# A change to a kernel

A Trainium2 kernel in raw Bass. Each change is traced through the code before it is run; then its result is given, and at the end why.

## The inputs

From the reference program:

~~~python
D_MODEL = 1024
BATCH = 1
SEQ = 256
DEPTH = 2
DEC_BATCH = 8
DEC_SEQ = 1
PAST_LEN = 2048
PAGE_SIZE = 128
GDN_HEAD_DIM = 128
GDN_HEADS = D_MODEL // GDN_HEAD_DIM
GDN_DK = GDN_HEAD_DIM
GDN_DV = GDN_HEAD_DIM
GDN_CONV = 4
GDN_CHUNK = 64
GDN_QK_W = GDN_HEADS * GDN_DK
GDN_V_W = GDN_HEADS * GDN_DV
GDN_CONV_CH = 2 * GDN_QK_W + GDN_V_W
GDN_IN_COLS = GDN_CONV_CH + GDN_V_W + 2 * GDN_HEADS
SC_WIDTH = 3
D_FF = ((8 * D_MODEL // 3) + 255) // 256 * 256
N_EXPERTS = 8
TOP_K = 2
D_FF_EXPERT = 7 * D_MODEL // 2
N_EVEN_LAYERS = (DEPTH + 1) // 2
N_ODD_LAYERS = DEPTH // 2
ALPHA = (2.0 * DEPTH) ** 0.25
BETA_INIT = (8.0 * DEPTH) ** -0.25
LN_EPS = 1e-5
NORM_EPS = 1e-6
kernel_name = 'hybrid_gdn_shortconv_moe_step'
_drawn_inputs = setup_inputs
def setup_inputs(seed: int = 0) -> dict:
    key = jax.random.key(seed)
    ks = jax.random.split(key, 24)
    nrm = lambda k, shape, s: jax.random.normal(k, shape, jnp.float32) * s
    dt = jnp.exp(jax.random.uniform(ks[9], (N_EVEN_LAYERS, GDN_HEADS), jnp.float32,
                                    minval=math.log(1e-3), maxval=math.log(1e-1)))
    return {
        'x_prompt': nrm(ks[0], (BATCH, SEQ, D_MODEL), 1.0),
        'x_sample': nrm(ks[1], (DEC_BATCH, DEC_SEQ, D_MODEL), 1.0),
        'state_gdn_S': nrm(ks[2], (N_EVEN_LAYERS, DEC_BATCH, GDN_HEADS, GDN_DK, GDN_DV), 0.1),
        'state_gdn_conv': nrm(ks[3], (N_EVEN_LAYERS, DEC_BATCH, GDN_CONV - 1, GDN_CONV_CH), 1.0),
        'state_sconv': nrm(ks[4], (N_ODD_LAYERS, DEC_BATCH, SC_WIDTH - 1, D_MODEL), 1.0),
        'ln_g': 1.0 + nrm(ks[5], (DEPTH, 2, D_MODEL), 0.02),
        'ln_b': nrm(ks[6], (DEPTH, 2, D_MODEL), 0.02),
        'gdn_w_in': nrm(ks[7], (N_EVEN_LAYERS, D_MODEL, GDN_IN_COLS), D_MODEL ** -0.5),
        'gdn_conv_w': nrm(ks[8], (N_EVEN_LAYERS, GDN_CONV, GDN_CONV_CH), GDN_CONV ** -0.5),
        'gdn_a_log': jnp.log(jax.random.uniform(ks[10], (N_EVEN_LAYERS, GDN_HEADS), jnp.float32,
                                                minval=1.0, maxval=16.0)),
        'gdn_dt_bias': dt + jnp.log(-jnp.expm1(-dt)),
        'gdn_norm_w': 1.0 + nrm(ks[11], (N_EVEN_LAYERS, GDN_DV), 0.02),
        'gdn_w_out': nrm(ks[12], (N_EVEN_LAYERS, GDN_V_W, D_MODEL), GDN_V_W ** -0.5 * BETA_INIT),
        'sc_w_in': nrm(ks[13], (N_ODD_LAYERS, D_MODEL, 3 * D_MODEL), D_MODEL ** -0.5),
        'sc_conv_w': nrm(ks[14], (N_ODD_LAYERS, SC_WIDTH, D_MODEL), SC_WIDTH ** -0.5),
        'sc_w_out': nrm(ks[15], (N_ODD_LAYERS, D_MODEL, D_MODEL), D_MODEL ** -0.5 * BETA_INIT),
        'ffn_w_gu': nrm(ks[16], (N_EVEN_LAYERS, D_MODEL, 2 * D_FF), D_MODEL ** -0.5),
        'ffn_w_down': nrm(ks[17], (N_EVEN_LAYERS, D_FF, D_MODEL), D_FF ** -0.5 * BETA_INIT),
        'moe_w_router': nrm(ks[18], (N_ODD_LAYERS, D_MODEL, N_EXPERTS), D_MODEL ** -0.5),
        'moe_w_gu': nrm(ks[19], (N_ODD_LAYERS, N_EXPERTS, D_MODEL, 2 * D_FF_EXPERT), D_MODEL ** -0.5),
        'moe_w_down': nrm(ks[20], (N_ODD_LAYERS, N_EXPERTS, D_FF_EXPERT, D_MODEL),
                          D_FF_EXPERT ** -0.5 * BETA_INIT),
    }
def setup_inputs(seed=0):
    import zlib
    import numpy as np
    out = dict(_drawn_inputs(seed))
    spreads = {}
    factors = {'gdn_norm_w': 7.139}
    for name, (base, spread) in spreads.items():
        noise = np.random.default_rng([zlib.crc32(name.encode()), seed]).standard_normal(out[name].shape)
        drawn = base * np.exp(spread * noise) if base else spread * noise
        out[name] = __import__('jax').numpy.asarray(drawn.astype(out[name].dtype))
    for name, factor in factors.items():
        out[name] = (out[name] * factor).astype(out[name].dtype)
    return out
~~~

## The kernel

This version passes the check below. Parts that the changes do not touch are left out, as marked.

~~~python
import concourse.bass as bass
from concourse import mybir
from contextlib import ExitStack
import math
D = 1024
KT = D // 128
NP, NS = 256, 8
N = NP + NS
HEADS = 8
CH = 128
NCH = NP // CH
LEVELS = 7
TAPS = 4
QKV = 3 * D
QT = QKV // 128
SCW = 3
FF = 2816
FT = FF // 128
EX = 8
FE = 3584
ALPHA = 4.0 ** 0.25
LN_EPS, NORM_EPS = 1e-5, 1e-6
SLOT = 2048
RAW, SPLIT = 7, 3
UNITS = FE // 512
EXPERT_SLOTS = 6 * UNITS
CAP = 128
TILES = -(-N // CAP)
# ... lines 29 to 34 left out
MOE0 = SCO0 + D // 256
WORDS = 53184
class Steps:
    def __init__(self, engine, semaphore, base=0):
        self.engine, self.semaphore, self.base, self.count = engine, semaphore, base, 0
    def __call__(self, instruction):
        instruction.then_inc(self.semaphore, 1)
        self.count += 1
        return instruction
    def wait(self):
        self.engine.wait_ge(self.semaphore, self.base + self.count)
def hybrid_step(nc, x_prompt, x_sample, state_gdn_S, state_gdn_conv, state_sconv, ln_g, ln_b, gdn_w_in,
# ... lines 47 to 50 left out
    ALU = mybir.AluOpType
    ACT = mybir.ActivationFunctionType
    X = mybir.AxisListType.X
    with ExitStack() as ctx:
        base = -(-nc.sbuf_base // 32) * 32
        ctx.enter_context(nc.sbuf_tensor("arena", [128, WORDS], F32))
        cursor = [base]
        def place(name, shape, dtype=F32, at=None):
            size = 4 * math.prod(shape[1:])
            size += -size % 32
            offset = cursor[0] if at is None else at
            if at is None:
                cursor[0] += size
            assert offset + size <= base + WORDS * 4, (name, offset + size - base)
            return nc.alloc_sbuf_tensor_at(name, shape, dtype, offset=offset)
        def sem(name):
            return ctx.enter_context(nc.semaphore(name))
# ... lines 68 to 70 left out
        ident = place("ident", [128, 128])
# ... lines 72 to 75 left out
        vecs = place("vecs", [128, KT, 27])
# ... lines 77 to 89 left out
        region = cursor[0]
# ... lines 91 to 93 left out
        T = place("T", [128, NCH, HEADS, CH])
# ... lines 95 to 98 left out
        TT = place("TT", [128, NCH, HEADS, CH])
        DM = place("DM", [128, NCH, HEADS, CH])
        a_at = cursor[0]
        AT = place("AT", [128, NCH, HEADS, CH])
        u_at = cursor[0]
        U = place("U", [128, 4, TAPS - 1 + N])
# ... lines 105 to 130 left out
        S = place("S", [128, HEADS, 128], at=u_at)
        gate_rows = nc.dram_tensor("gate_rows", [2, HEADS, NP], F32).ap()
        delta_rows = nc.dram_tensor("delta_rows", [HEADS, NS, 128], F32).ap()
# ... lines 134 to 154 left out
        xn = place("xn", [128, 3, D], at=region)
        acc = place("acc", [128, 3, D], at=region + 12 * D)
# ... lines 157 to 164 left out
        JOBS = EX * TILES
# ... lines 166 to 172 left out
        before = place("before", [128, EX, EX], at=tab_at + 2016)
# ... lines 174 to 177 left out
        flag = place("flag", [128, 8], at=tab_at + 2400)
# ... lines 179 to 189 left out
        gbw = place("gbw", [128, KT, 2, EX], at=tab_at + 3200)
        sgb = place("sgb", [128, 2, EX], at=tab_at + 3712)
        nmr = place("nmr", [128, 3], at=tab_at + 3776)
        seat_i = place("seat_i", [128, CAP], I32, at=tab_at + 3808)
        seat = place("seat", [128, CAP], at=tab_at + 4320)
        onehot = place("onehot", [128, 3, CAP], at=region + 24 * D)
        xf = place("xf", [128, KT, CAP], at=region + 28 * D)
        vec2_g = place("vec2_g", [128, D], at=region + 52 * D)
        vec2_b = place("vec2_b", [128, D], at=region + 56 * D)
        vec_g = place("vec_g", [128, D], at=region + 66 * D)
        vec_b = place("vec_b", [128, D], at=region + 70 * D)
        xgh = place("xgh", [128, KT, CAP], F32R, at=xs_at)
        xgl = place("xgl", [128, KT, CAP], F32R, at=xs_at + 4 * D)
        rows_b = place("rows_b", [128, 3, D], at=base + 2 * 4 * SLOT)
        zeros = place("zeros", [128, 256], at=zeros_at)
        tok = nc.dram_tensor("tok", [JOBS + 2, CAP, D], F32).ap()
        tok_rows = tok.rearrange("j p d -> (j p) d")
        bank = [ctx.enter_context(nc.psum_tensor(f"bank{i}", [128, 512], F32)) for i in range(8)]
        def heads(b):
            return bank[b][:, :].rearrange("p (h i) -> p h i", h=4)
        raw_in = [sem(f"raw_in{i}") for i in range(RAW)]
# ... lines 211 to 247 left out
        sgb_psum, nmr_ready, onehot_ready, xf_ready = (
            sem("sgb_psum"), sem("nmr_ready"), sem("onehot_ready"), sem("xf_ready"))
        logit_psum, top_ready, ex_ready, sel_ready, rank_psum, tiles_ready, xn_psum, xn_ready = (
            sem("logit_psum"), sem("top_ready"), sem("ex_ready"), sem("sel_ready"), sem("rank_psum"),
            sem("tiles_ready"), sem("xn_psum"), sem("xn_ready"))
        rows_ready, zero_out, scattered, xrow_in, xg_psum, xgh_ready, xgl_ready, acc_ready = (
            sem("rows_ready"), sem("zero_out"), sem("scattered"), sem("xrow_in"), sem("xg_psum"), sem("xgh_ready"),
            sem("xgl_ready"), sem("acc_ready"))
        y_last = sem("y_last")
        sgx_ready, hx_ready, ht_psum, hth_ready, htl_ready, y_sb, y_stored, a_in = (
            sem("sgx_ready"), sem("hx_ready"), sem("ht_psum"), sem("hth_ready"), sem("htl_ready"), sem("y_sb"),
            sem("y_stored"), sem("a_in"))
        b_in = [sem(f"b_in{i}") for i in range(3)]
        vec_in, var_ready, log_ready, rstd_ready, y_ready, y_out = (
            sem("vec_in"), sem("var_ready"), sem("log_ready"), sem("rstd_ready"), sem("y_ready"), sem("y_out"))
        def cols(w, at, n=256):
            return w[:, at:at + n].rearrange("(k p) f -> p k f", p=128)
# ... lines 265 to 274 left out
        def unit_first(u):
            return 0 if u == 0 else 4 + 6 * (u - 1)
        def down_first(u):
            return 8 + 6 * u if u < UNITS - 1 else EXPERT_SLOTS - 2
        def load(eng, n, src, before=0):
            r = n % RAW
            dst = raw[:, r, :].rearrange("p (k f) -> p k f", k=src.shape[1])
            if not isinstance(before, int) or n >= RAW:
                eng.wait_ge(slot_used, before + (n - RAW + 1))
            eng.dma_start(dst, src).then_inc(raw_in[r], 16)
        def split_high(eng, n, before=0, rounds=0):
            eng.wait_ge(raw_in[n % RAW], rounds + 16 * (n // RAW + 1))
            if n >= SPLIT:
                eng.wait_ge(slot_used, before + (n - SPLIT + 1))
            eng.activation(high[:, n % SPLIT, :], raw[:, n % RAW, :], ACT.Copy).then_inc(high_ready, 1)
        def split_low(eng, n, before=0):
            eng.wait_ge(high_ready, before + (n + 1))
            eng.tensor_tensor(low[:, n % RAW, :], raw[:, n % RAW, :], high[:, n % SPLIT, :].bitcast(F32),
                              ALU.subtract).then_inc(low_ready, 1)
# ... lines 294 to 310 left out
        def row_bank(tt, h):
            return 4 + tt if h == 0 else (0, 1, 7)[tt]
        def order(s, c, g):
            return 4 * (s - 1) + 2 * c + g + 1
        def halves(block, s, second):
            return block.rearrange("p h (n t r) -> p h n t r", t=2, r=1 << s)[:, :, :, second, :]
        def packed(b, part, s):
            return bank[b][:, 256 * part:256 * part + 256].rearrange("p (h n r) -> p h n r", h=4, r=1 << s)
        lns = [(0, 1), (1, 2), (2, None), (3, None)]
        def ln_row(l):
            return l, 4 + l
# ... lines 322 to 334 left out
                    def gate_up(u):
                        for w in range(2):
                            for kh in range(2):
                                n = MOE0 + unit_first(u) + 2 * w + kh
                                at = w * FE + 512 * u
                                load(sp_, n, moe_w_gu[0, bass.ds(e, 1), 512 * kh:512 * kh + 512, at:at + 512]
                                     .rearrange("a (k p) f -> p (a k) f", p=128), before=done)
                    def down(u):
                        for kh in range(2):
                            n = MOE0 + down_first(u) + kh
                            at = 512 * u + 256 * kh
                            load(sp_, n, moe_w_down[0, bass.ds(e, 1), at:at + 256, :]
                                 .rearrange("a (k p) f -> p (a k) f", p=128), before=done)
# ... lines 348 to 376 left out
        def _(pool):
# ... lines 378 to 433 left out
            def load_state(h):
                pool.dma_start(s0f[:, h % 2, :, :], state_gdn_S[0, :, h].rearrange("b k v -> k b v")).then_inc(sf_in[h % 2], 16)
                pool.dma_start(dB[:, h % 2, :, :], delta_rows[h:h + 1].to_broadcast([128, NS, 128])).then_inc(sf_in[h % 2], 16)
            load_state(0)
            load_state(1)
# ... lines 439 to 452 left out
            for l, at in ((0, vec2_g), (1, vec_g)):
                pool.dma_start(at[:, :], ln_g[1, l:l + 1, :].to_broadcast([128, D])).then_inc(vec_in, 16)
            for l, at in ((0, vec2_b), (1, vec_b)):
                pool.dma_start(at[:, :], ln_b[1, l:l + 1, :].to_broadcast([128, D])).then_inc(vec_in, 16)
            for a in range(2):
                ins = pool.tensor_tensor(gbw[:, :, a, :], wr[:, :, :], vecs[:, :, 4 * a + 2:4 * a + 3].to_broadcast([128, KT, EX]),
                                         ALU.mult)
            ins.then_inc(const_ready, 1)
            pool.wait_ge(stail_sb, 2)
            pool.dma_start(sconv_prompt[0, 0, :, :], stail_nat[0:2, :]).then_inc(stail_out, 16)
# ... lines 463 to 480 left out
            pool.tensor_copy(ebase[:, :], ebase_i[:, :]).then_inc(const_ready, 1)
            pool.wait_ge(slot_used, MOE0)
            pool.memset(ysb[:, 0:512], 0.0).then_inc(y_sb, 1)
            pool.memset(ysb[:, 512:1024], 0.0).then_inc(y_sb, 1)
            pool.wait_ge(y_sb, 2)
            pool.wait_ge(xn_ready, 6)
            pool.wait_ge(xg_psum, 2)
            pool.wait_ge(vec_in, 64)
            step(pool.tensor_tensor(xn[:, :, :], xn[:, :, :], vec2_g[:, :].rearrange("p (o d) -> p o d", o=1)
                                    .to_broadcast([128, 3, D]), ALU.mult))
            step.wait()
            step(pool.tensor_tensor(xn[:, :, :], xn[:, :, :], vec2_b[:, :].rearrange("p (o d) -> p o d", o=1)
                                    .to_broadcast([128, 3, D]), ALU.add))
            step.wait()
            pool.wait_ge(rows_ready, 1)
            pool.wait_ge(zero_out, 16 * (JOBS + 2))
            for c in range(2):
                for tt in range(3):
                    n_tok = 128 if tt < 2 else NS
                    pool.indirect_dma_start(
                        out=tok_rows, out_offset=bass.IndirectOffsetOnAxis(ap=row_i[0:n_tok, c, tt:tt + 1], axis=0),
                        in_=xn[0:n_tok, tt, :], in_offset=None).then_inc(scattered, 16)
            pool.tensor_scalar(acc[:, :, :], xn[:, :, :], ALPHA, None, ALU.mult).then_inc(acc_ready, 1)
            pool.wait_ge(scattered, 96)
            pool.wait_ge(tiles_ready, 1)
            final = pool.value_load(rounds_i[0:1, 1:2], min_val=EX - 1, max_val=JOBS - 1)
            def gather_rows(c, tt, to, semaphore):
                n_tok = 128 if tt < 2 else NS
                pool.indirect_dma_start(
                    out=to[0:n_tok, tt, :], out_offset=None, in_=tok_rows,
                    in_offset=bass.IndirectOffsetOnAxis(ap=row_i[0:n_tok, c, tt:tt + 1], axis=0)).then_inc(semaphore, 16)
            pool.wait_ge(y_stored, final * 16 + 16)
            step(pool.tensor_tensor(flag[:, 3:4], flag[:, 0:1], flag[:, 1:2], ALU.add))
            step.wait()
            for tt in (2, 0, 1):
                gather_rows(0, tt, rows_a, a_in)
            pool.wait_ge(y_last, 16)
            for tt in (2, 0, 1):
                gather_rows(1, tt, rows_b, b_in[tt])
            pool.wait_ge(y_out, 48)
            pool.wait_ge(hist_out, 48)
            pool.wait_ge(tail_out, 32)
            for i in range(2):
# ... lines 524 to 526 left out
        def _(act):
# ... lines 528 to 542 left out
            for k in range(KT):
                act.wait_ge(xT_psum, k + 1)
                act.activation(xh[:, k, :], bank[k][:, 0:N], ACT.Copy).then_inc(xh_ready, 1)
            for n in range(SPLIT):
                split_high(act, n)
            act.wait_ge(nat_T, 3)
            for i in range(2):
                act.activation(taps[:, 12 * i:12 * i + 12, :],
                               bank[4 + i][:, 0:336].rearrange("p (t c) -> p t c", c=28), ACT.Copy).then_inc(taps_ready, 1)
            act.activation(vecs[:, :, :], bank[6][:, 0:216].rearrange("p (t c) -> p t c", c=27), ACT.Copy)\
                .then_inc(taps_ready, 1)
# ... lines 554 to 563 left out
            for n in range(OUT0):
                act.wait_ge(slot_used, n + 1)
                for t in range(2):
                    f = 2 * n + t
                    src = bank[2 * (n % 2) + t][:, 0:N]
                    if f < QT:
                        if f >= 4:
                            act.wait_ge(conv_done, f - 3)
                        act.activation(U[:, f % 4, TAPS - 1:], src, ACT.Copy).then_inc(proj_out, 1)
                    else:
                        act.activation(zgate[:, f - QT, :], src, ACT.Copy).then_inc(proj_out, 1)
                split_high(act, n + SPLIT)
                for t in range(2):
# ... lines 577 to 657 left out
            def values(c):
                for g in range(2):
                    act.wait_ge(vn_psum, 2 * c + g + 1)
                    act.activation(P1[:, c, 4 * g:4 * g + 4, :], heads(g), ACT.Copy).then_inc(vn_ready, 1)
            def out_squares(c):
                for g in range(2):
                    act.wait_ge(o_psum, 2 * c + g + 1)
                    act.activation(T[:, c, 4 * g:4 * g + 4, :], heads(4 - 2 * c + g), ACT.Square).then_inc(osq_ready, 1)
            def out_inverse(c):
                for g in range(2):
                    act.wait_ge(osq_psum, 2 * c + g + 2)
                    act.activation(T[:, c, 4 * g:4 * g + 4, :], heads(6 + g), ACT.Ln, scale=1.0 / 128,
                                   bias=eps[:, 0:1]).then_inc(osq_log, 1)
                for g in range(2):
                    act.wait_ge(osq_log, 2 * c + g + 2)
                    act.activation(T[:, c, 4 * g:4 * g + 4, :], T[:, c, 4 * g:4 * g + 4, :], ACT.Exp, scale=-0.5).then_inc(osq_inv, 1)
            def out_high(i, hs, cs):
                act.wait_ge(on_ready, i)
                act.activation(xh[:, hs, cs], qkv[:, 16 + hs.start:16 + hs.stop, cs], ACT.Copy).then_inc(xh_ready, 1)
# ... lines 677 to 691 left out
            def layer_norm(l, split):
# ... lines 693 to 708 left out
                if split:
                    act.wait_ge(x_new, 8 * l + 8)
                    act.activation(xh[:, KT - 1, :], xres[:, KT - 1, :], ACT.Copy).then_inc(xh_ready, 1)
            layer_norm(0, True)
            act.wait_ge(hist_out, 48)
            for i in range(FF // 256):
                n = GU0 + 2 * i
                if i < 3:
                    for t in range(2):
                        act.wait_ge(tail_psum, 2 * i + t + 1)
                        act.activation(tail_nat[:, 1024 * i + 512 * t:1024 * i + 512 * t + 512],
                                       bank[4 * (i % 2) + 2 + t][0:11, :], ACT.Copy).then_inc(tail_sb, 1)
                act.wait_ge(slot_used, n + 1)
                for t in range(2):
# ... lines 723 to 726 left out
                for t in range(2):
                    act.wait_ge(h_ready, 2 * i + t + 1)
                    act.activation(hh[:, 2 * i + t, :], hf[:, 2 * (i % 2) + t, :], ACT.Copy).then_inc(hh_ready, 1)
                split_high(act, n + 1 + SPLIT)
                if 1 <= i <= HEADS:
                    h = i - 1
                    act.wait_ge(sf_in[h % 2], 32 * (h // 2 + 1))
                    for b in range(NS):
                        ins = act.activation(dB[:, h % 2, b, :], dB[:, h % 2, b, :], ACT.Copy, scale=kS[:, h, b:b + 1])
                    ins.then_inc(outer_ready, 1)
            for n in range(DOWN0, SCI0):
                act.wait_ge(slot_used, n + 1)
                split_high(act, n + SPLIT)
            layer_norm(1, True)
            for i in range(D // 256):
                n = SCI0 + 2 * i
                act.wait_ge(slot_used, n + 1)
                for t in range(2):
                    if i >= 2:
                        act.wait_ge(u_ready, 2 * (i - 2) + t + 1)
                    act.activation(cc[:, 2 * (i % 2) + t, :], bank[4 * (i % 2) + t][:, 0:N], ACT.Copy).then_inc(c_copied, 1)
                split_high(act, n + SPLIT)
                act.wait_ge(slot_used, n + 2)
                split_high(act, n + 1 + SPLIT)
            for i in range(D // 256):
                n = SCI0 + 2 * D // 256 + i
                for t in range(2):
                    act.wait_ge(sy_ready, 2 * i + t + 1)
                    act.activation(yh[:, 2 * i + t, :], sy[:, 2 * (i % 2) + t, :], ACT.Copy).then_inc(yh_ready, 1)
                split_high(act, n + SPLIT)
            for i in range(2):
                act.wait_ge(stail_psum, i + 1)
                act.activation(stail_nat[:, 512 * i:512 * i + 512], bank[4 + i][0:10, :], ACT.Copy).then_inc(stail_sb, 1)
            for n in range(SCO0, MOE0):
                act.wait_ge(slot_used, n + 1)
                split_high(act, n + SPLIT)
            act.preload_act_table_set("natural_log")
            act.wait_ge(var_ready, 1)
            act.activation(rstd_n[:, :], moments[:, :, 1], ACT.Ln, bias=eps[:, 1:2]).then_inc(log_ready, 1)
            act.wait_ge(log_ready, 1)
            act.activation(rstd_n[:, :], rstd_n[:, :], ACT.Exp, scale=-0.5).then_inc(rstd_ready, 1)
            act.wait_ge(nmr_ready, 1)
            act.wait_ge(const_ready, 8)
            for h in range(2):
                for tt in range(3):
                    p = 128 if tt < 2 else NS
                    act.activation(xn[0:p, tt, 512 * h:512 * h + 512], bank[row_bank(tt, h)][0:p, :], ACT.Identity,
                                   scale=rstd_n[0:p, tt:tt + 1], bias=nmr[0:p, tt:tt + 1]).then_inc(xn_ready, 1)
            act.wait_ge(top_ready, 1)
            act.activation(gates[:, :, :], gates[:, :, :], ACT.Exp).then_inc(ex_ready, 1)
            def gathered(jobs):
                for g in range(2):
                    act.wait_ge(xg_psum, jobs * 2 + (g + 1))
                    act.activation(xgh[:, 4 * g:4 * g + 4, :], heads(2 + g), ACT.Copy).then_inc(xgh_ready, 1)
            for g in range(2):
                act.wait_ge(xf_ready, g + 1)
                act.activation(xgh[:, 4 * g:4 * g + 4, :], xf[:, 4 * g:4 * g + 4, :], ACT.Copy).then_inc(xgh_ready, 1)
            act.wait_ge(tiles_ready, 1)
            tiles = act.value_load(rounds_i[0:1, 0:1], min_val=1, max_val=TILES)
            with act.Fori(0, tiles) as t:
                with act.Fori(0, EX) as e:
                    job = t * EX + e
                    done, rounds = job * EXPERT_SLOTS, job * (16 * EXPERT_SLOTS // RAW)
                    units = job * UNITS
                    def hidden_T(u):
                        act.wait_ge(ht_psum, units + (u + 1))
                        act.activation(hth[:, u % 2, :], bank[6 + u % 2][:, :], ACT.Copy).then_inc(hth_ready, 1)
                    for i in range(EXPERT_SLOTS):
                        for u in range(UNITS):
                            if i == unit_first(u) + 1:
                                act.wait_ge(slot_used, done + (MOE0 + i + 1))
                                act.activation(sgx[:, u % 2, :], bank[2 * (u % 2)][:, :], ACT.Silu).then_inc(sgx_ready, 1)
                                if u:
# ... lines 800 to 803 left out
                        if i == EXPERT_SLOTS - 1:
                            act.wait_ge(slot_used, done + (MOE0 + i + 1))
                            act.wait_ge(y_stored, job * 16 + 16)
                            act.activation(ysb[:, 0:512], bank[4][:, :], ACT.Copy).then_inc(y_sb, 1)
                        split_high(act, MOE0 + i + SPLIT, done, rounds)
            act.preload_act_table_set("natural_log")
# ... lines 810 to 814 left out
        def _(dve):
            step = Steps(dve, dve_step)
            for k in range(KT):
                dve.wait_ge(xh_ready, k + 1)
                step(dve.tensor_copy(xres[:, k, :], bank[k][:, 0:N]))
                dve.tensor_tensor(xl[:, k, :], bank[k][:, 0:N], xh[:, k, :].bitcast(F32), ALU.subtract).then_inc(xl_ready, 1)
            for n in range(SPLIT):
                split_low(dve, n)
# ... lines 823 to 837 left out
            def normalise(g):
                dve.wait_ge(sq_inv, g + 1)
                v = qkv[:, 4 * g:4 * g + 4, 0:NP]
                if g < 2:
                    dve.scalar_tensor_tensor(v, v, 128 ** -0.5, squares[:, :, :], ALU.mult, ALU.mult).then_inc(qk_ready, 1)
                else:
                    dve.tensor_tensor(v, v, squares[:, :, :], ALU.mult).then_inc(qk_ready, 1)
# ... lines 845 to 859 left out
            def decay_exponent(c):
                for h in range(HEADS):
                    ins = dve.tensor_scalar(DM[:, c, h, :], gB[:, h, CH * c:CH * c + CH], gcol[:, c, 0, h:h + 1], 0.0,
                                            ALU.subtract, ALU.min)
                ins.then_inc(d_ready, 1)
            def decay_masks(c):
                dve.wait_ge(e_ready, c + 1)
                step(dve.tensor_tensor(DM[:, c, :, :], DM[:, c, :, :],
                                       upper[:, :].rearrange("p (o i) -> p o i", o=1).to_broadcast([128, 8, CH]), ALU.mult))
                step.wait()
                step(dve.tensor_tensor(AT[:, c, :, :], DM[:, c, :, :], bB[:, :, CH * c:CH * c + CH], ALU.mult))
            def key_products(k):
                hs = slice(4 * k, 4 * k + 4)
                dve.wait_ge(kk_psum, k + 1)
                step.wait()
                for c in range(NCH):
                    dve.tensor_tensor(AT[:, c, hs, :], heads(4 + 2 * k + c), AT[:, c, hs, :], ALU.mult).then_inc(at_ready, 1)
            def query_products(k):
                hs = slice(4 * k, 4 * k + 4)
                dve.wait_ge(qkp_psum, k + 1)
                for c in range(NCH):
                    dve.tensor_tensor(DM[:, c, hs, :], heads(4 + 2 * k + c), DM[:, c, hs, :], ALU.mult).then_inc(qkm_ready, 1)
# ... lines 882 to 996 left out
            def out_scaled(c, g, i):
                hs, cs = slice(4 * g, 4 * g + 4), slice(CH * c, CH * c + CH)
                dve.wait_ge(osq_inv, 2 * c + g + 2)
                step(dve.tensor_tensor(T[:, c, hs, :], T[:, c, hs, :], zgate[:, hs, cs], ALU.mult))
                step.wait()
                dve.tensor_tensor(qkv[:, 16 + 4 * g:20 + 4 * g, cs], heads(4 - 2 * c + g), T[:, c, hs, :], ALU.mult).then_inc(on_ready, 1)
            def out_low(i, hs, cs):
                dve.wait_ge(xh_ready, 8 + i)
                dve.tensor_tensor(xl[:, hs, cs], qkv[:, 16 + hs.start:16 + hs.stop, cs], xh[:, hs, cs].bitcast(F32),
                                  ALU.subtract).then_inc(xl_ready, 1)
# ... lines 1007 to 1024 left out
            def add_residual(d, b):
                dve.scalar_tensor_tensor(xres[:, d, :], xres[:, d, :], ALPHA, bank[b][:, 0:N], ALU.mult, ALU.add)\
                    .then_inc(res_ready, 1)
# ... lines 1028 to 1130 left out
            def row_stats(h):
                for tt in range(3):
                    p = 128 if tt < 2 else NS
                    dve.wait_ge(xn_psum, 3 * h + tt + 1)
                    step(dve.bn_stats(stats[0:p, tt, h, :], bank[row_bank(tt, h)][0:p, :]))
            for n in range(SCO0, MOE0):
# ... lines 1137 to 1141 left out
                if n == SCO0:
                    dve.wait_ge(sgb_psum, 1)
                    step(dve.tensor_copy(sgb[:, :, :], bank[7][:, 0:16].rearrange("p (a e) -> p a e", a=2)))
                if n == SCO0 + 2:
# ... lines 1146 to 1149 left out
            for tt in range(3):
                p = 128 if tt < 2 else NS
                ins = dve.bn_aggr(moments[0:p, tt, :], stats[0:p, tt, :, :].rearrange("p g s -> p (g s)"))
            ins.then_inc(var_ready, 1)
            dve.wait_ge(var_ready, 1)
            dve.wait_ge(rstd_ready, 1)
# ... lines 1156 to 1173 left out
            dve.tensor_tensor(gates[:, :, :], logits[:, :, :], top[:, :].rearrange("p (t o) -> p t o", o=1)
                              .to_broadcast([128, 3, EX]), ALU.subtract).then_inc(top_ready, 1)
            for tt in range(3):
                step(dve.tensor_tensor(cmp_eq[:, tt, :, :], cmp_eq[:, tt, :, :], before[:, :, :], ALU.mult))
            step.wait()
            step(dve.tensor_tensor(cmp_gt[:, :, :, :], cmp_gt[:, :, :, :], cmp_eq[:, :, :, :], ALU.add))
            step.wait()
            step(dve.tensor_reduce(rank[:, :, :], cmp_gt[:, :, :, :], X, ALU.add))
            step.wait()
            step(dve.tensor_scalar(sel[:, :, :], rank[:, :, :], 1.5, None, ALU.is_lt))
            step.wait()
            dve.tensor_tensor(sel[:, :, :], sel[:, :, :], valid[:, :, :], ALU.mult).then_inc(sel_ready, 1)
            dve.wait_ge(rank_psum, 1)
            step(dve.tensor_tensor(rank[:, :, :], bank[3][:, 0:24].rearrange("p (t e) -> p t e", t=3),
                                   ebase[:, :].rearrange("p (o e) -> p o e", o=1).to_broadcast([128, 3, EX]), ALU.add))
            for k in range(1, TILES):
                step(dve.tensor_scalar(over[:, k - 1, :, :], bank[3][:, 0:24].rearrange("p (t e) -> p t e", t=3),
                                       CAP * k + 0.5, CAP * (EX - 1.0), ALU.is_gt, ALU.mult))
            step(dve.tensor_reduce(most[:, 0:1], bank[3][:, 24:32], X, ALU.max))
# ... lines 1193 to 1199 left out
            for tt in range(3):
                ins = dve.tensor_scalar(onehot[:, tt, :], seat[:, :], last_at[:, tt, 0:1], None, ALU.is_equal)
            ins.then_inc(onehot_ready, 1)
            step(dve.tensor_tensor(first_at[:, :, :], first_at[:, :, :], last_at[:, :, :], ALU.add))
            step(dve.tensor_reduce(row_f[:, 1, :], last_at[:, :, :], X, ALU.max))
            step.wait()
            step(dve.tensor_reduce(row_f[:, 0, :], first_at[:, :, :], X, ALU.min))
            step.wait()
            dve.tensor_scalar(row_i[:, :, :], row_f[:, :, :], -1.0, None, ALU.add).then_inc(rows_ready, 1)
            step(dve.tensor_scalar(most[:, 1:2], most[:, 0:1], float(CAP), 1.0, ALU.is_gt, ALU.add))
            step(dve.tensor_scalar(most[:, 2:3], most[:, 0:1], float(2 * CAP), None, ALU.is_gt))
# ... lines 1211 to 1232 left out
                step(dve.tensor_tensor(at[:, :, :], at[:, :, :], gates[:, :, :], ALU.mult))
            step.wait()
            for c, at in enumerate((first_at, last_at)):
                step(dve.tensor_reduce(gate_ab[:, c, :], at[:, :, :], X, ALU.add))
            def gathered(jobs):
                for g in range(2):
                    dve.wait_ge(xgh_ready, jobs * 2 + (g + 1))
                    dve.tensor_tensor(xgl[:, 4 * g:4 * g + 4, :], heads(2 + g), xgh[:, 4 * g:4 * g + 4, :].bitcast(F32),
                                      ALU.subtract).then_inc(xgl_ready, 1)
            for g in range(2):
                dve.wait_ge(xg_psum, g + 1)
                for d in range(4 * g, 4 * g + 4):
                    ins = dve.tensor_scalar(xf[:, d, :], heads(2 + g)[:, d % 4, :], vecs[:, d, 2:3], vecs[:, d, 6:7], ALU.mult, ALU.add)
                ins.then_inc(xf_ready, 1)
            split_low(dve, MOE0 + SPLIT - 1)
            for g in range(2):
                dve.wait_ge(xgh_ready, g + 1)
                dve.tensor_tensor(xgl[:, 4 * g:4 * g + 4, :], xf[:, 4 * g:4 * g + 4, :], xgh[:, 4 * g:4 * g + 4, :].bitcast(F32),
                                  ALU.subtract).then_inc(xgl_ready, 1)
            tiles = dve.value_load(rounds_i[0:1, 0:1], min_val=1, max_val=TILES)
            with dve.Fori(0, tiles) as t:
                with dve.Fori(0, EX) as e:
                    job = t * EX + e
                    done, units = job * EXPERT_SLOTS, job * UNITS
                    def hidden_T(u):
                        dve.wait_ge(hth_ready, units + (u + 1))
                        dve.tensor_tensor(htl[:, u % 2, :], bank[6 + u % 2][:, :], hth[:, u % 2, :].bitcast(F32),
                                          ALU.subtract).then_inc(htl_ready, 1)
                    for i in range(EXPERT_SLOTS):
                        for u in range(UNITS):
                            if i == unit_first(u) + 1 and u:
                                hidden_T(u - 1)
                            if i == unit_first(u) + 3:
                                dve.wait_ge(slot_used, done + (MOE0 + i + 1))
                                dve.wait_ge(sgx_ready, units + (u + 1))
                                dve.tensor_tensor(hx[:, u % 2, :], sgx[:, u % 2, :], bank[2 * (u % 2) + 1][:, :],
# ... lines 1269 to 1272 left out
                        if i == EXPERT_SLOTS - 1:
                            dve.wait_ge(slot_used, done + (MOE0 + i + 1))
                            dve.wait_ge(y_stored, job * 16 + 16)
                            dve.tensor_copy(ysb[:, 512:1024], bank[5][:, :]).then_inc(y_sb, 1)
                        split_low(dve, MOE0 + i + SPLIT, done)
            dve.wait_ge(a_in, 48)
            dve.wait_ge(acc_ready, 1)
            for tt in (2, 0, 1):
                p = 128 if tt < 2 else NS
                step(dve.scalar_tensor_tensor(acc[0:p, tt, :], rows_a[0:p, tt, :], gate_ab[0:p, 0, tt:tt + 1],
                                              acc[0:p, tt, :], ALU.mult, ALU.add))
            for tt in (2, 0, 1):
                p = 128 if tt < 2 else NS
# ... lines 1286 to 1294 left out
                if tt == 1:
                    ins.then_inc(var_ready, 1)
                else:
                    step(ins)
            step.wait()
            dve.wait_ge(var_ready, 2)
            dve.wait_ge(vec_in, 64)
            for tt in (2, 0, 1):
                step(dve.scalar_tensor_tensor(acc[:, tt, :], acc[:, tt, :], moments[:, tt, 0:1], vec_g[:, :],
# ... lines 1304 to 1308 left out
                                         ALU.mult, ALU.add).then_inc(y_ready, 1)
        @block.tensor
        def _(pe):
            pe.wait_ge(const_ready, 5)
            pe.wait_ge(x_in, 32)
            idn = ident[:, :]
            for k in range(KT):
                ks = slice(128 * k, 128 * k + 128)
                for c in range(2):
                    pe.transpose(bank[k][:, 128 * c:128 * c + 128], xnat[:, c, ks], idn)
                pe.transpose(bank[k][:, NP:N], xsnat[:, ks], ident[0:8, 0:8]).then_inc(xT_psum, 1)
            pe.wait_ge(nat_in, 16 * 9)
            for i in range(2):
# ... lines 1322 to 1338 left out
            def square_sums(g):
                pe.wait_ge(sq_ready, g + 1)
                if g >= 2:
                    pe.wait_ge(sq_log, 2 * g - 2)
                for i in range(2):
                    pe.matmul(bank[4 + 2 * (g % 2) + i][:, :], ones[:, :], squares[:, 2 * i:2 * i + 2, :].rearrange("p t i -> p (t i)"),
                              start=True, stop=True).then_inc(sq_psum, 1)
            def decode(b):
                pe.wait_ge(s0_in[b % 3], 16 * (b // 3 + 1))
                for h in range(HEADS):
                    at = N + 2 * (HEADS * b + h)
                    last = pe.matmul(bank[2][:, at:at + 2], s0[:, b % 3, h, :], qkv[:, h:h + 9:8, NP + b], start=True, stop=True)
                last.then_inc(dec_psum, 1)
            def products(k, f):
                for c in range(NCH):
                    cs = slice(CH * c, CH * c + CH)
                    for h in range(4 * k, 4 * k + 4):
                        last = pe.matmul(heads(4 + 2 * k + c)[:, h % 4, :], qkv[:, 8 + h, cs], qkv[:, f + h, cs], start=True, stop=True)
                return last
# ... lines 1358 to 1414 left out
            def natural(c, f):
                cs = slice(CH * c, CH * c + CH)
                for g in range(2):
                    for h in range(4):
                        last = pe.transpose(heads(4 * c + 2 + g)[:, h, :], qkv[:, f + 4 * g + h, cs], idn)
                    last.then_inc(nat_psum, 1)
# ... lines 1421 to 1457 left out
            def values(c):
                for g in range(2):
                    if c:
                        pe.wait_ge(r_ready, g + 1)
                    else:
                        pe.wait_ge(nat_ready, 4 + 2)
                    pe.wait_ge(t_ready, order(LEVELS - 1, c, g))
                    for h in range(4 * g, 4 * g + 4):
                        last = pe.matmul(heads(g)[:, h % 4, :], TT[:, c, h, :], Vn[:, c, h, :], start=True, stop=True)
                    last.then_inc(vn_psum, 1)
            def state(c, b):
                for g in range(2):
                    for h in range(4 * g, 4 * g + 4):
                        last = pe.matmul(heads(b + g)[:, h % 4, :], Kn[:, c, h, :], P1[:, c, h, :], start=True, stop=True)
                    last.then_inc(s_psum, 1)
            def out_sums(c):
                for g in range(2):
                    pe.wait_ge(osq_ready, 2 * c + g + 2)
                    if c:
                        pe.wait_ge(osq_log, g + 2)
                    pe.matmul(bank[6 + g][:, :], ones[:, :], T[:, c, 4 * g:4 * g + 4, :].rearrange("p h i -> p (h i)"),
                              start=True, stop=True).then_inc(osq_psum, 1)
# ... lines 1480 to 1507 left out
            def out_arrives(k):
                if k % 2 == 0:
                    pe.wait_ge(xh_ready, 8 + 4 + k // 2 + 1)
                    pe.wait_ge(xl_ready, 8 + 4 + k // 2 + 1)
# ... lines 1512 to 1515 left out
            def layer_norm(l):
                for k in range(KT):
                    if l < 3:
                        pe.wait_ge(res_ready, 8 * l + k + 1)
                    last = pe.matmul(bank[4][:, 0:N], ones[:, :], xres[:, k, :], start=k == 0, stop=k == KT - 1)
                last.then_inc(mean_psum, 1)
                for k in range(KT):
                    pe.wait_ge(lnsq_ready, 8 * l + k + 1)
                    last = pe.matmul(bank[5][:, 0:N], ones[:, :], lnsq[:, k, :], start=k == 0, stop=k == KT - 1)
                last.then_inc(var_psum, 1)
# ... lines 1526 to 1579 left out
            for k in range(KT):
                last = pe.matmul(bank[7][:, 0:16], ones[:, :], gbw[:, k, :, :].rearrange("p a e -> p (a e)"),
                                 start=k == 0, stop=k == KT - 1)
            last.then_inc(sgb_psum, 1)
            def row_tiles(k):
                h = k // 4
                for tt in range(3):
                    n_tok = 128 if tt < 2 else NS
                    for q in (k, k + 1):
                        last = pe.transpose(bank[row_bank(tt, h)][0:n_tok, 128 * (q % 4):128 * (q % 4) + 128],
                                            xres[:, q, 128 * tt:128 * tt + n_tok], idn)
                    if k % 4 == 2:
                        last.then_inc(xn_psum, 1)
# ... lines 1593 to 1606 left out
            for tt in range(3):
                n_tok = 128 if tt < 2 else NS
                for k in range(KT):
                    last = pe.matmul(bank[2][0:n_tok, 8 * tt:8 * tt + 8], xres[:, k, 128 * tt:128 * tt + n_tok], gbw[:, k, 0, :],
                                     start=k == 0, stop=k == KT - 1)
            last.then_inc(logit_psum, 1)
            pe.wait_ge(sel_ready, 1)
            for tt in range(4):
                for s in range(min(tt + 1, 3)):
                    last = pe.matmul(bank[3][:, 8 * tt:8 * tt + 8], upper[:, :] if s == tt else ones[:, :], sel[:, s, :],
                                     start=s == 0, stop=s == min(tt, 2))
            last.then_inc(rank_psum, 1)
            def transpose_rows(jobs):
                pe.wait_ge(xrow_in, jobs * 16)
                for g in range(2):
                    for d in range(4):
                        ds = slice(512 * g + 128 * d, 512 * g + 128 * d + 128)
                        last = pe.transpose(heads(2 + g)[:, d, :], xrow[:, ds], idn)
                    last.then_inc(xg_psum, 1)
            pe.wait_ge(xn_ready, 6)
            pe.wait_ge(onehot_ready, 1)
            for g in range(2):
                for d in range(4 * g, 4 * g + 4):
                    for tt in range(3):
                        n_tok = 128 if tt < 2 else NS
                        last = pe.matmul(heads(2 + g)[:, d % 4, :], xn[0:n_tok, tt, 128 * d:128 * d + 128], onehot[0:n_tok, tt, :],
                                         start=tt == 0, stop=tt == 2)
                last.then_inc(xg_psum, 1)
            pe.wait_ge(tiles_ready, 1)
            tiles = pe.value_load(rounds_i[0:1, 0:1], min_val=1, max_val=TILES)
            with pe.Fori(0, tiles) as t:
                with pe.Fori(0, EX) as e:
                    job = t * EX + e
                    done, units = job * EXPERT_SLOTS, job * UNITS
                    def gate_or_up(u, w):
# ... lines 1642 to 1656 left out
                    def transpose_hidden(u):
                        pe.wait_ge(hx_ready, units + (u + 1))
                        if u >= 2:
                            pe.wait_ge(htl_ready, units + (u - 1))
                        for q in range(4):
                            last = pe.transpose(bank[6 + u % 2][:, 128 * q:128 * q + 128], hx[:, u % 2, 128 * q:128 * q + 128], idn)
                        last.then_inc(ht_psum, 1)
                    def down(u):
                        pe.wait_ge(hth_ready, units + (u + 1))
                        pe.wait_ge(htl_ready, units + (u + 1))
                        if u == 0:
                            pe.wait_ge(y_sb, job * 2 + 2)
                        for kh in range(2):
                            n = MOE0 + down_first(u) + kh
# ... lines 1671 to 1685 left out
                            last.then_inc(slot_used, 1)
                    pe.wait_ge(xgh_ready, job * 2 + 2)
                    pe.wait_ge(xgl_ready, job * 2 + 2)
                    for u in range(UNITS):
                        gate_or_up(u, 0)
# ... lines 1691 to 1698 left out
_INS = ['x_prompt', 'x_sample', 'state_gdn_S', 'state_gdn_conv', 'state_sconv', 'ln_g', 'ln_b', 'gdn_w_in',
        'gdn_conv_w', 'gdn_a_log', 'gdn_dt_bias', 'gdn_norm_w', 'gdn_w_out', 'sc_w_in', 'sc_conv_w', 'sc_w_out',
        'ffn_w_gu', 'ffn_w_down', 'moe_w_router', 'moe_w_gu', 'moe_w_down']
_OUTS = [(1, 256, 1024), (8, 1, 1024), (1, 1, 8, 128, 128), (1, 8, 8, 128, 128), (1, 1, 3, 3072), (1, 8, 3, 3072),
         (1, 1, 2, 1024), (1, 8, 2, 1024)]
def kernel(**inputs):
# ... lines 1705 to 1710 left out
    for name in _INS:
        a = _np.ascontiguousarray(inputs[name])
        arrays[f"in_{name}_dram"] = a
        args.append(nc.dram_tensor(f"in_{name}_dram", a.shape, _mybir.dt.from_np(a.dtype), kind="ExternalInput").ap())
    for i, shape in enumerate(_OUTS):
        args.append(nc.dram_tensor(f"out_{i}_dram", shape, _mybir.dt.float32, kind="ExternalOutput").ap())
# ... lines 1717 to 1720 left out
~~~

## The check

Each version is built for the chip and then run in the instruction-level simulator with its race detector on. The run must end, and the outputs must be finite and agree with the reference within bounds. A version can fail by a data race, a semaphore race, a deadlock, NaN or inf, wrong values, a read of memory that it has not written, or a refusal by the build. The simulator fills memory that was never written with NaN and refuses most reads of bytes that still belong to an earlier tile.

## Change 1, to the kernel above

~~~diff
--- before.py
+++ after.py
@@ -193,7 +193,7 @@
         seat_i = place("seat_i", [128, CAP], I32, at=tab_at + 3808)
         seat = place("seat", [128, CAP], at=tab_at + 4320)
         onehot = place("onehot", [128, 3, CAP], at=region + 24 * D)
-        xf = place("xf", [128, KT, CAP], at=region + 28 * D)
+        xf = place("xf", [128, KT, CAP], at=region + 74 * D)
         vec2_g = place("vec2_g", [128, D], at=region + 52 * D)
         vec2_b = place("vec2_b", [128, D], at=region + 56 * D)
         vec_g = place("vec_g", [128, D], at=region + 66 * D)
@@ -484,14 +484,6 @@
             pool.memset(ysb[:, 512:1024], 0.0).then_inc(y_sb, 1)
             pool.wait_ge(y_sb, 2)
             pool.wait_ge(xn_ready, 6)
-            pool.wait_ge(xg_psum, 2)
-            pool.wait_ge(vec_in, 64)
-            step(pool.tensor_tensor(xn[:, :, :], xn[:, :, :], vec2_g[:, :].rearrange("p (o d) -> p o d", o=1)
-                                    .to_broadcast([128, 3, D]), ALU.mult))
-            step.wait()
-            step(pool.tensor_tensor(xn[:, :, :], xn[:, :, :], vec2_b[:, :].rearrange("p (o d) -> p o d", o=1)
-                                    .to_broadcast([128, 3, D]), ALU.add))
-            step.wait()
             pool.wait_ge(rows_ready, 1)
             pool.wait_ge(zero_out, 16 * (JOBS + 2))
             for c in range(2):
@@ -500,7 +492,6 @@
                     pool.indirect_dma_start(
                         out=tok_rows, out_offset=bass.IndirectOffsetOnAxis(ap=row_i[0:n_tok, c, tt:tt + 1], axis=0),
                         in_=xn[0:n_tok, tt, :], in_offset=None).then_inc(scattered, 16)
-            pool.tensor_scalar(acc[:, :, :], xn[:, :, :], ALPHA, None, ALU.mult).then_inc(acc_ready, 1)
             pool.wait_ge(scattered, 96)
             pool.wait_ge(tiles_ready, 1)
             final = pool.value_load(rounds_i[0:1, 1:2], min_val=EX - 1, max_val=JOBS - 1)
@@ -514,6 +505,9 @@
             step.wait()
             for tt in (2, 0, 1):
                 gather_rows(0, tt, rows_a, a_in)
+            pool.wait_ge(y_sb, final * 2 + 4)
+            step(pool.tensor_tensor(flag[:, 3:4], flag[:, 0:1], flag[:, 1:2], ALU.add))
+            step.wait()
             pool.wait_ge(y_last, 16)
             for tt in (2, 0, 1):
                 gather_rows(1, tt, rows_b, b_in[tt])
@@ -767,8 +761,8 @@
             act.activation(rstd_n[:, :], rstd_n[:, :], ACT.Exp, scale=-0.5).then_inc(rstd_ready, 1)
             act.wait_ge(nmr_ready, 1)
             act.wait_ge(const_ready, 8)
-            for h in range(2):
-                for tt in range(3):
+            for tt in range(3):
+                for h in range(2):
                     p = 128 if tt < 2 else NS
                     act.activation(xn[0:p, tt, 512 * h:512 * h + 512], bank[row_bank(tt, h)][0:p, :], ACT.Identity,
                                    scale=rstd_n[0:p, tt:tt + 1], bias=nmr[0:p, tt:tt + 1]).then_inc(xn_ready, 1)
@@ -776,11 +770,9 @@
             act.activation(gates[:, :, :], gates[:, :, :], ACT.Exp).then_inc(ex_ready, 1)
             def gathered(jobs):
                 for g in range(2):
-                    act.wait_ge(xg_psum, jobs * 2 + (g + 1))
-                    act.activation(xgh[:, 4 * g:4 * g + 4, :], heads(2 + g), ACT.Copy).then_inc(xgh_ready, 1)
-            for g in range(2):
-                act.wait_ge(xf_ready, g + 1)
-                act.activation(xgh[:, 4 * g:4 * g + 4, :], xf[:, 4 * g:4 * g + 4, :], ACT.Copy).then_inc(xgh_ready, 1)
+                    act.wait_ge(xf_ready, jobs * 2 + (g + 1))
+                    act.activation(xgh[:, 4 * g:4 * g + 4, :], xf[:, 4 * g:4 * g + 4, :], ACT.Copy).then_inc(xgh_ready, 1)
+            gathered(0)
             act.wait_ge(tiles_ready, 1)
             tiles = act.value_load(rounds_i[0:1, 0:1], min_val=1, max_val=TILES)
             with act.Fori(0, tiles) as t:
@@ -1183,6 +1175,9 @@
             step(dve.tensor_scalar(sel[:, :, :], rank[:, :, :], 1.5, None, ALU.is_lt))
             step.wait()
             dve.tensor_tensor(sel[:, :, :], sel[:, :, :], valid[:, :, :], ALU.mult).then_inc(sel_ready, 1)
+            split_low(dve, MOE0 + SPLIT - 1)
+            dve.wait_ge(xn_ready, 6)
+            dve.wait_ge(vec_in, 64)
             dve.wait_ge(rank_psum, 1)
             step(dve.tensor_tensor(rank[:, :, :], bank[3][:, 0:24].rearrange("p (t e) -> p t e", t=3),
                                    ebase[:, :].rearrange("p (o e) -> p o e", o=1).to_broadcast([128, 3, EX]), ALU.add))
@@ -1236,19 +1231,21 @@
                 step(dve.tensor_reduce(gate_ab[:, c, :], at[:, :, :], X, ALU.add))
             def gathered(jobs):
                 for g in range(2):
+                    dve.wait_ge(xg_psum, jobs * 2 + (g + 1))
+                    for d in range(4 * g, 4 * g + 4):
+                        ins = dve.tensor_scalar(xf[:, d, :], heads(2 + g)[:, d % 4, :], vecs[:, d, 2:3], vecs[:, d, 6:7],
+                                                ALU.mult, ALU.add)
+                    ins.then_inc(xf_ready, 1)
+                for g in range(2):
                     dve.wait_ge(xgh_ready, jobs * 2 + (g + 1))
-                    dve.tensor_tensor(xgl[:, 4 * g:4 * g + 4, :], heads(2 + g), xgh[:, 4 * g:4 * g + 4, :].bitcast(F32),
+                    dve.tensor_tensor(xgl[:, 4 * g:4 * g + 4, :], xf[:, 4 * g:4 * g + 4, :], xgh[:, 4 * g:4 * g + 4, :].bitcast(F32),
                                       ALU.subtract).then_inc(xgl_ready, 1)
-            for g in range(2):
-                dve.wait_ge(xg_psum, g + 1)
-                for d in range(4 * g, 4 * g + 4):
-                    ins = dve.tensor_scalar(xf[:, d, :], heads(2 + g)[:, d % 4, :], vecs[:, d, 2:3], vecs[:, d, 6:7], ALU.mult, ALU.add)
-                ins.then_inc(xf_ready, 1)
-            split_low(dve, MOE0 + SPLIT - 1)
-            for g in range(2):
-                dve.wait_ge(xgh_ready, g + 1)
-                dve.tensor_tensor(xgl[:, 4 * g:4 * g + 4, :], xf[:, 4 * g:4 * g + 4, :], xgh[:, 4 * g:4 * g + 4, :].bitcast(F32),
-                                  ALU.subtract).then_inc(xgl_ready, 1)
+            gathered(0)
+            for tt in range(3):
+                step(dve.scalar_tensor_tensor(acc[:, tt, :], xn[:, tt, :], ALPHA, vec2_g[:, :], ALU.mult, ALU.mult))
+            step.wait()
+            for tt in range(3):
+                step(dve.scalar_tensor_tensor(acc[:, tt, :], vec2_b[:, :], ALPHA, acc[:, tt, :], ALU.mult, ALU.add))
             tiles = dve.value_load(rounds_i[0:1, 0:1], min_val=1, max_val=TILES)
             with dve.Fori(0, tiles) as t:
                 with dve.Fori(0, EX) as e:
@@ -1276,7 +1273,7 @@
                             dve.tensor_copy(ysb[:, 512:1024], bank[5][:, :]).then_inc(y_sb, 1)
                         split_low(dve, MOE0 + i + SPLIT, done)
             dve.wait_ge(a_in, 48)
-            dve.wait_ge(acc_ready, 1)
+            step.wait()
             for tt in (2, 0, 1):
                 p = 128 if tt < 2 else NS
                 step(dve.scalar_tensor_tensor(acc[0:p, tt, :], rows_a[0:p, tt, :], gate_ab[0:p, 0, tt:tt + 1],
@@ -1312,6 +1309,9 @@
             pe.wait_ge(const_ready, 5)
             pe.wait_ge(x_in, 32)
             idn = ident[:, :]
+            def keep_running(count, b):
+                for i in range(count):
+                    pe.transpose(bank[b][:, 128 * (i % 4):128 * (i % 4) + 128], ident[:, :], idn)
             for k in range(KT):
                 ks = slice(128 * k, 128 * k + 128)
                 for c in range(2):
@@ -1610,12 +1610,16 @@
                     last = pe.matmul(bank[2][0:n_tok, 8 * tt:8 * tt + 8], xres[:, k, 128 * tt:128 * tt + n_tok], gbw[:, k, 0, :],
                                      start=k == 0, stop=k == KT - 1)
             last.then_inc(logit_psum, 1)
+            pe.wait_ge(sgb_psum, 1)
+            keep_running(24, 6)
             pe.wait_ge(sel_ready, 1)
             for tt in range(4):
                 for s in range(min(tt + 1, 3)):
                     last = pe.matmul(bank[3][:, 8 * tt:8 * tt + 8], upper[:, :] if s == tt else ones[:, :], sel[:, s, :],
                                      start=s == 0, stop=s == min(tt, 2))
             last.then_inc(rank_psum, 1)
+            pe.wait_ge(xn_ready, 6)
+            keep_running(12, 6)
             def transpose_rows(jobs):
                 pe.wait_ge(xrow_in, jobs * 16)
                 for g in range(2):
@@ -1632,6 +1636,7 @@
                         last = pe.matmul(heads(2 + g)[:, d % 4, :], xn[0:n_tok, tt, 128 * d:128 * d + 128], onehot[0:n_tok, tt, :],
                                          start=tt == 0, stop=tt == 2)
                 last.then_inc(xg_psum, 1)
+            keep_running(20, 6)
             pe.wait_ge(tiles_ready, 1)
             tiles = pe.value_load(rounds_i[0:1, 0:1], min_val=1, max_val=TILES)
             with pe.Fori(0, tiles) as t:
~~~

### Trace

1. The diff, in order.
 - `xf` moves from `region + 28 * D` to `region + 74 * D`.
 - Pool loses `wait_ge(xg_psum, 2)`, `wait_ge(vec_in, 64)`, the two in-place `xn` operations and the `acc` write with `acc_ready`. It gains a wait on `y_sb` and one more `flag[:, 3:4]` add.
 - Act swaps the `h` and `tt` loops that write `xn`. Its `gathered` now waits `xf_ready` and copies `xf`, for job 0 too.
 - DVE moves `split_low(dve, MOE0 + SPLIT - 1)` earlier and adds waits on `xn_ready` and `vec_in`. It builds `xf` in `gathered` from `heads(2 + g)`, and writes `acc` itself from `xn`, `vec2_g` and `vec2_b`.
 - DVE's final `acc_ready` wait becomes `step.wait()`.
 - PE gains `keep_running(count, b)`, transposes of `ident` into `bank[b]`, called three times with b = 6, plus waits on `sgb_psum` and `xn_ready`.

2. New place of `xf`: 8 × 128 × 4 = 4096 bytes = 4 D, so it spans 74 D to 78 D. `vec_b` starts at 70 D and takes 4096 bytes, so it ends at 74 D and does not overlap. Other names at hidden offsets (`tab_at`, `xs_at`, `zeros_at`) cannot be placed. The writer before every read is DVE's `tensor_scalar`, with `xf_ready` incremented after it.

3. Pool's scatter. Does `xn` still hold finished data when the indirect DMA reads it? `pool.wait_ge(xn_ready, 6)` stays, and Act increments `xn_ready` six times, once per (tt, h). The swapped loops change only the order within those six, and every printed wait on `xn_ready` asks for 6. The rows in `tok` are now the unscaled ones; the affine is applied later by `vecs[:, d, 2:3]` and `vecs[:, d, 6:7]` in `gathered`. An empty seat gives the bias row, which no token gathers.

4. Handshake in `gathered`, job 0: PE increments `xg_psum` to 1 and 2, DVE waits g + 1, writes `xf` and raises `xf_ready` to 1 and 2. Act waits those, writes `xgh` and raises `xgh_ready`; DVE then subtracts into `xgl`. For jobs = 1 the waits become 3 and 4 on each semaphore. Could DVE overwrite `xf` for job 1 while Act still reads job 0's? DVE waited on `xgh_ready` up to 2 before leaving job 0, so those reads are finished.

5. `acc` on DVE. Its inputs are covered by `dve.wait_ge(xn_ready, 6)` and `dve.wait_ge(vec_in, 64)`; the four vec DMAs give 64. `step.wait()` separates the multiply from the add. The add runs `vec2_b * ALPHA + acc`, giving ALPHA·(xn·g + b), the former value. All operands are SBUF, legal for the vector engine. At the tail, the new `step.wait()` orders the add before the gate accumulation. Pool's gather into `rows_a` waits `y_stored` of `final * 16 + 16` with final at least 7, which follows DVE's job 0 and so its `xn` reads.

6. The new Pool wait: `y_sb` gets 2 from the memsets and 2 per job. After job `final` that is 2 + 2(final + 1) = final·2 + 4, the exact total, so it is reachable. The repeated write of `flag[:, 3:4]` follows a `step.wait()`, so the two writes are ordered.

7. `keep_running(24, 6)` writes `bank[6][:, 128 * (i % 4): ... + 128]`. For i = 0 that is columns 0 to 127, for i = 3 columns 384 to 511, for i = 23 again 384 to 511; all 128 partitions. So the whole of bank 6 is overwritten with the identity. What lives in bank 6 at that point?

8. `row_bank(tt, h)` returns `4 + tt if h == 0 else (0, 1, 7)[tt]`. For tt = 2, h = 0 it is bank 6. `row_tiles(k)` puts the transposed `xres` of the eight decode tokens there: partitions 0 to 7, with `q % 4` from 0 to 3, so columns 0 to 511. Its readers are DVE's `bn_stats(stats[0:p, tt, h, :], bank[row_bank(tt, h)][0:p, :])` and Act's `act.activation(xn[0:p, tt, 512 * h:...], bank[row_bank(tt, h)][0:p, :], ACT.Identity, ...)`, the latter raising `xn_ready`.

9. Does anything order the first call after Act's read? The lines are `last.then_inc(logit_psum, 1)`, `pe.wait_ge(sgb_psum, 1)`, `keep_running(24, 6)`. `sgb_psum` is incremented by PE's own matmul into bank 7, issued earlier, so that wait says nothing about Act or bank 6. `pe.wait_ge(sel_ready, 1)` and `pe.wait_ge(xn_ready, 6)` come only after the 24 transposes.

10. Could an earlier wait cover it? The lines between `row_tiles` and the logits are left out in part. Act's read cannot happen before all six `xn_psum` increments, since `var_ready` needs the statistics of both halves. After those it still needs `rstd_ready`, `nmr_ready` and the two table activations. An `xn_ready` wait hidden there would make the printed one before the one-hot matmuls redundant, and nothing printed shows one. The preceding logit matmuls read `xres` and `gbw` and write bank 2; they do not depend on Act's `xn`.

11. Consequence: PE writes bank 6, partitions 0 to 127, while Act's read of bank 6 for tt = 2, h = 0 is unordered with it. The Trainium skill's PSUM page states that a TensorE write and a ScalarE access of one bank and quadrant at once raise a collision, and that the hardware does not arbitrate. Even without an overlap in time, PE may finish 24 short transposes well before the variance, Ln, Exp and `nmr` chain, and identity rows would then be read as decode-token activations. The read also has a matching write that nothing orders.

12. The later calls: `keep_running(12, 6)` follows `pe.wait_ge(xn_ready, 6)`, so Act's reads are done; `keep_running(20, 6)` follows it on PE. In the job loop the first user of bank 6 is PE's own `transpose_hidden(0)`, in order behind it. Only the first call stands open.

13. Forecast: the other hunks close on their semaphores, apart from the hidden offsets. The unordered overwrite of bank 6 by the first `keep_running` against Act's `xn` read holds on every schedule, and the race detector should report it before values are compared.

Verdict before the run: it fails with a data race (chance of passing: 6 in 100).

### Result

The version failed with a data race.

~~~text
PsumBankConflict: PSUM bank conflict (core 0): Activation READ(bank6) and the earlier PE WRITE(bank6) both use PSUM bank 6, partitions 0-31, and nothing orders them: the earlier instruction is PE instruction #4038 and engine Activation is only synchronized with PE instructions through #3996.
Prior Instruction I-8116 :  PE Matmult out=[dt.float32@bank6_set+128:[[512, 128], [1, 128]]] in=[dt.float32@ident_52_set:[[128, 128], [1, 128]], dt.float32@ident_52_set:[[128, 128], [1, 128]]] start_tensor_calc=True stop_tensor_calc=True is_transpose=True tile_size=(128, 128) tile_position=(0, 0) 
Current Instruction I-1886 : ACT Activation out=[dt.float32@xn_123_set+2048:[[3072, 8], [1, 512]]] in=[dt.float32@bank6_set:[[512, 8], [1, 512]], dt.float32@nmr_158_set+2:[[3, 8], [1, 1]], dt.float32@rstd_n_155_set+2:[[3, 8], [1, 1]], 0] func=ActivationFunctionType.Identity  update:S[xn_ready]++1
~~~

## Trying a fix

Step 9 already names it: the message's PE #4038, a transpose of `ident` into bank6_set+128, belongs to `keep_running(24, 6)`, unordered with Activation's tt = 2, h = 0 read. That filler needs a bank without readers; bank 3 fits, holding no row tiles and being rewritten by the rank matmuls.

~~~diff
--- before.py
+++ after.py
@@ -1612,5 +1612,5 @@
             last.then_inc(logit_psum, 1)
             pe.wait_ge(sgb_psum, 1)
-            keep_running(24, 6)
+            keep_running(24, 3)
             pe.wait_ge(sel_ready, 1)
             for tt in range(4):
~~~

`row_bank` never returns 3 and the logits use bank 2. The rank matmuls follow in PE order, start afresh, and their readers wait on `rank_psum`. Earlier readers of bank 3 likely precede the last residual addition, which the logits already need; that rests partly on left-out lines. The later fillers follow `xn_ready` of 6. The remaining risk is an overlap of the moved `xf`, or of the earlier `acc` write, with a tile at a hidden offset. Chance of passing: 79 in 100.

The patched version passed the check.

The run confirms that bank 3 is free of unordered accesses at that call and that no second fault stood behind the first; it was not run on a chip. The patch cures the fault: all 24 filler transposes stay at the same point and no wait is added. That earlier readers of bank 3 are finished there was, as the forecast says, partly a guess at left-out lines. The moved `xf` and the earlier `acc` write passed only together with the rest.

## Why change 1 failed

The rule is in the message and on the Trainium skill's PSUM page: accesses of two engines to one bank and the same 32-partition quadrant need an order between them, whichever columns they use. Before the change, the next PE write of bank 6 printed after `row_tiles` was `transpose_hidden(0)`, behind `pe.wait_ge(xn_ready, 6)`; no wait was needed earlier.

A chip could be harmed too (not run): the skill page says PSUM collisions are not arbitrated, and without overlap identity values could replace the rows.

The trace in hindsight. The forecast of the trace was right. Steps 7 to 9 decided it and hold. Step 10 argued over partly left-out PE lines; the message settles that no hidden wait ordered the pair. Step 11's "well before" is a timing guess. Step 6's "the exact total" rests on left-out lines that set `rounds_i`; the patched version keeps that wait, so its pass settles in the simulator that the count is reached, not that it is the exact total.

To carry over. When filler matmuls are added to PE, list every live tile in the target PSUM bank, helper-computed banks such as `row_bank` included, and check that PE's waits before the filler, directly or through a chain of other waits, put it after every reader on another engine; a wait on PE's own increment does not do so. A bank with no live tile, where other engines' earlier accesses are already ordered before the filler and their later ones behind it, as in the patch, needs no new wait.
